# A change to a kernel

A Trainium2 kernel in raw Bass. Each change is traced through the code before it is run; then its result is given, and at the end why.

## The inputs

From the reference program:

~~~python
D_MODEL = 1024
BATCH = 1
SEQ = 512
DEPTH = 1
MEM_LEN = 256
A_HEADS = 8
A_HEAD_DIM = 64
A_WIDTH = A_HEADS * A_HEAD_DIM
MOBA_BLOCK = 256
MOBA_TOPK = 3
Q_BLOCK = 128
G_HEADS = 4
G_WIDTH = D_MODEL - A_WIDTH
G_HEAD_V = G_WIDTH // G_HEADS
G_KEY_WIDTH = G_WIDTH // 2
G_HEAD_K = G_KEY_WIDTH // G_HEADS
G_GATE_RANK = 16
G_GATE_NORM = 16.0
G_CHUNK = 64
MIX_WIDTH = A_WIDTH + G_WIDTH
IN_SPLITS = (A_WIDTH, A_WIDTH, A_WIDTH, G_KEY_WIDTH, G_KEY_WIDTH, G_WIDTH, G_GATE_RANK, G_WIDTH)
IN_COLS = 3 * A_WIDTH + 2 * G_KEY_WIDTH + G_WIDTH + G_GATE_RANK + G_WIDTH
X_HEADS = 4
X_HEAD_DIM = D_MODEL // X_HEADS
D_FF = 4 * D_MODEL
RP_BUCKETS = 32
RP_MAX_DIST = 128
EPS = 1e-6
GMLP_WIDTH = 512
GMLP_GROUPS = 4
GMLP_GROUP_DIM = GMLP_WIDTH // GMLP_GROUPS
CHUNK = 128
ATTN_PATTERNS = ((128, 1), (512, 4), (2048, 16))
N_ATTN_GROUPS = len(ATTN_PATTERNS)
HEADS_PER_GROUP = 4
HEAD_DIM = 128
ATTN_GROUP_WIDTH = HEADS_PER_GROUP * HEAD_DIM
ROPE_DIM = HEAD_DIM // 4
def setup_inputs(seed=0):
    out = dict(first_inputs(seed))
    for name, value in second_inputs(seed + 1).items():
        if name != "x":
            out[name + "_2"] = value
    return out
def setup_inputs(seed=0):
    import zlib
    import numpy as np
    out = dict(_drawn_inputs(seed))
    spreads = {}
    factors = {'norm_xattn': 8.0,
     'norm_mem': 6.001,
     'b_gate_2': 8.0,
     'ln_v_bias_2': 5.854,
     'norm_mlp': 3.855}
    for name, (base, spread) in spreads.items():
        noise = np.random.default_rng([zlib.crc32(name.encode()), seed]).standard_normal(out[name].shape)
        drawn = base * np.exp(spread * noise) if base else spread * noise
        out[name] = __import__('jax').numpy.asarray(drawn.astype(out[name].dtype))
    for name, factor in factors.items():
        out[name] = (out[name] * factor).astype(out[name].dtype)
    return out
~~~

## The kernel

This version passes the check below. Parts that the changes do not touch are left out, as marked.

~~~python
import math
from contextlib import ExitStack
from itertools import chain
import numpy as np
import concourse.bass as bass
from concourse import mybir
F32 = mybir.dt.float32
F32R = mybir.dt.float32r
I32 = mybir.dt.int32
ACT = mybir.ActivationFunctionType
ALU = mybir.AluOpType
AX = mybir.AxisListType
P = 128
T = 512
TT = T // P
D = 1024
KC = D // P
M = 256
# ... lines 19 to 25 left out
B_HEADS, B_DIM = 4, 128
PATTERNS = 3
RADIUS = 64
ROPE_DIM = 32
# ... lines 30 to 74 left out
INTO = ("q1", (0, 0), "q6", "q5", "q7", (0, 1), (1, 0))
# ... lines 76 to 83 left out
        self.kind, self.banks, self.fill = kind, banks, fill
        self.n, self.h, self.p = n, h, p
        self.out, self.major, self.src, self.dst = out, major, src, dst
        self.rows, self.half, self.bank, self.blk, self.mid = rows, half, bank, blk, mid
        self.first, self.splits = first, splits
        self.ready, self.qk_ready, self.after = ready, qk_ready, after
        self.tiles, self.gains, self.chunks, self.row, self.row_n = tiles, gains, chunks, row, row_n
        self.of = of
# ... lines 92 to 95 left out
        self.part, self.sum_a, self.sq = part, sum_a, sq
        self.nth, self.halved, self.mode, self.made = nth, halved, mode, made
# ... lines 98 to 101 left out
class Schedule:
# ... lines 103 to 109 left out
        self.mine, self.coming = [], [self.unit(("first", t)) for t in range(4)]
# ... lines 111 to 127 left out
    def add(self, kind, banks=(), counts=(), **more):
        fields = dict(more)
        for name, n in dict(counts).items():
            fields[name] = self.count(name, n)
        st = Step(kind, list(banks), [self.fill(b) for b in banks], **fields)
        (self.items if self.body is None else self.body).append(st)
        return st
# ... lines 135 to 177 left out
        elif kind in UNITS:
# ... lines 179 to 182 left out
        self.before = (list(self.fills), dict(self.counts), self.group, self.n_units, self.n_raw, self.n_down)
# ... lines 184 to 195 left out
        more = self.turns - 1
# ... lines 197 to 213 left out
        for _ in self.bank_steps(*args, **more):
            pass
    def bank_steps(self, out, major, src, rows=KC, banks=4, halves=1, ready=None, blk=0, mid=None, dst=None, p=None,
             after=None, fused=False, pairs=False, by_tile=False, halved=None, of=None, in_parts=False, banks_at=None):
        g, together = self.group, []
        self.group += 1
        self.mine = self.coming
# ... lines 221 to 281 left out
        for _ in steps:
# ... lines 283 to 285 left out
    def products(self, dst, first=False):
        g = self.group
        self.group += 1
        self.mine = self.coming
# ... lines 290 to 293 left out
        place = {u.slot: j for j, u in enumerate(self.mine)}
        ends = []
        squared = self.count("sq", 0)
        sums = self.add("sums", counts={"sum_a": 4}, sq=squared, held=self.count("lo_a", 0)).sum_a
        held = self.count("lo_a", 7)
        for j in range(7):
# ... lines 300 to 302 left out
            for u in self.coming:
                after = place.get(u.slot, -1)
                if after + 1 == j:
                    splits.append(self.split_of(u, [ends[after]] if after >= 0 else [(3, self.fills_of(3))]))
            ends.append((bank + 1, self.cell(self.fills[bank + 1] + 1, ("bank", bank + 1))))
            yield self.add("product", banks, n=j, dst=dst, first=first, splits=splits,
                           units=[self.placed(self.mine[j])], held=held, of=ends, sum_a=sums, sq=squared)
        self.last_bank = 5
def at(count, turn, plus=0):
    value, growth = count
    if turn is None or growth == 0:
        return value + plus
    assert value + plus > 0
# ... lines 316 to 326 stand in the diff
    s.applied, s.scaled_at, s.rstd_at, s.gained = [None] * TT, [None] * TT, {}, {}
    s.turned, s.added = {}, {}
    def go(steps, n):
        for _ in range(n):
            next(steps, None)
    def scale_rms(src, tt, at_):
        if at_ == "evac":
            at_ = ready()
        return s.add("scale_rms", src=src, n=tt, ready=at_)
    def scale_by(src, tt):
        st = s.add("scale", counts={"rstd": 1, "xn": 1}, src=src, n=tt)
        if tt == 0:
            s.scaled = st.xn
    def scale(src, tt, at_):
        scale_rms(src, tt, at_)
        scale_by(src, tt)
    def transposed(tiles, gains, dst, src, of=None):
        chunks = [4, 5, 6, 7, 0, 1, 2, 3] if src == "mix" else list(range(KC))
        st = s.add("turn", range(KC), {"hi": KC}, tiles=tiles, gains=gains, dst=dst, src=src, chunks=chunks,
                   ready=all_out() if src == "mix" else None, of=of)
        return [(chunks.index(c), st.fill[chunks.index(c)], 1) for c in range(KC)]
    def norm(gain, dst, tiles=TT, of=None):
# ... lines 349 to 358 left out
    def moments(mode, tt, yg=None):
        st = s.add("moments", (), {"rstd": 1}, mode=mode, n=tt, yg=yg, mean=s.added["mix" if mode == "mix" else (mode, tt)])
# ... lines 361 to 364 left out
        st = s.add("apply", (), counts, mode=mode, n=tt, rstd=[s.rstd_at[mode, tt], 0],
                   made=None if from_psum else [s.gained[mode, tt], 0], ready=s.gained[mode, tt] if from_psum else None)
# ... lines 367 to 371 left out
        st = s.add("again", (), {"rstd": 1, "sq_sum": 2}, n=tt, xrows=s.applied[tt], mean=s.added["again", tt])
        s.rstd_at["again", tt] = st.rstd[0]
    def gain(tt):
        st = s.add("gain", (), {"xn": 2}, n=tt, rstd=[s.rstd_at["again", tt], 0])
# ... lines 376 to 378 left out
        st = s.add("turn2", (b, b + 1), mode=mode, n=tt, xn=s.scaled_at[tt])
# ... lines 380 to 397 left out
    def filled_by(st):
        return [(b, f, 1) for b, f in zip(st.banks, st.fill)]
    def run_mlp(dst, after_last, last):
        def up(after=None):
# ... lines 402 to 405 left out
        sums = s.count("sum_a", 4)
# ... lines 407 to 412 left out
        for _ in range(2):
# ... lines 414 to 417 left out
        up(after="fold")
        after_last()
        steps = s.bank_steps("add", "tok", "parts", rows=4, halves=2, dst=dst)
# ... lines 421 to 424 left out
        last(s.bank_steps("add", "tok", "act", rows=4, halves=2, dst=dst, by_tile=True))
# ... lines 426 to 463 left out
    def weights(p):
        turned_p.append(s.add("sa_t", SCORES, n=p, held=s.count("shares_t", 2)))
# ... lines 466 to 468 left out
        st = s.add("mem_turn", banks, {"hi": len(chunks)}, chunks=chunks, xn=s.scaled)
# ... lines 470 to 492 left out
    st = s.add("og_turn", (4, 5, 6, 7), {"hi": 4})
# ... lines 494 to 514 left out
    xo = s.ahead(s.bank_steps("add", "tok", "mid", dst="x", blk=0, in_parts=True))
# ... lines 516 to 530 left out
    tile_by_tile(s.bank_steps("add", "tok", "mid", dst="x", blk=1), lambda tt: scale("x", tt, "evac"))
# ... lines 532 to 536 left out
        for dst in ("q", "k"):
# ... lines 538 to 558 left out
        of = []
# ... lines 560 to 567 left out
        go(s.project0, 4)
    s.gemm("up", "T", "act", ready=act_ready, pairs=True)
    run_mlp("x", lambda: s.add("load2", ready=all_out()), first_end)
    go(s.project0, 16)
# ... lines 572 to 579 stand in the diff
            go(steps, 1)
            t = s.add("bt_t", t_banks, h=h, p=p, ready=filled_by(qk))
            early = p > 0 and h + 1 < B_HEADS
            if early:
# ... lines 584 to 590 stand in the diff
        s.add("stats", p=p, ready=all_out())
    attended, v_done = all_out(), ready()
    steps = s.bank_steps("u", "T", "act")
    go(steps, 1)
# ... lines 595 to 606 left out
    s.add("ybsplit", counts={"hi": 1}, ready=filled_by(ya))
    for n in range(2, 4):
        s.gemm("gate", "T", "act", blk=n)
    s.gemm("bra", "T", "mid", rows=4, halves=2, mid=0, ready=filled_by(ya))
    s.gemm("merge", "T", "mid", rows=4, halves=2, mid=1, after="yb")
    merged_ready = [(b, count, half - 1) for half in range(2) for b, count, _ in ready()]
# ... lines 613 to 619 left out
        st = next(steps)
# ... lines 621 to 636 left out
    of = []
# ... lines 638 to 654 left out
def two_blocks(nc, a, out):
    s = make_schedule()
    with ExitStack() as ctx:
# ... lines 658 to 689 left out
        ident = const("ident", [P])
        cols = const("cols", [NCOLS])
        row = const("row", [D])
# ... lines 693 to 711 left out
        band = const("band", [3 * P])
# ... lines 713 to 757 left out
        p_x = [place(f"p_x{h}", spot(n)[0], [TT, M], skip=spot(n)[1] * KB) for h, n in enumerate((0, 1, 0, 3))]
        pt_x = [place(f"pt_x{h}", spot(h)[0], [MT, T], skip=(spot(h)[1] + 8) * KB) for h in range(X_HEADS)]
        sq = place("sq", "v", [4, T])
        s1, s2, s3, s4 = (place(name, "u", [2, 2 * P], skip=2 * n * KB) for n, name in enumerate(("s1", "s2", "s3", "s4")))
# ... lines 762 to 767 left out
        top_, low_ = slice(0, 2 * P), slice(2 * P, T)
        parts = (sq[:, 0:2, top_], sq[:, 2:4, top_], s2[:], s1[:], s3[:], s4[:], sq[:, 2:4, low_])
        part_sums = (0, 0, 3, 1, 2, 4, 0)
        sums = {dst: place(f"sums_{dst}", where, [4, 2, 512]) for dst, where in (("x", "y"), ("y", "x"))}
        sums_of = {dst: {f"q{n}": sums[dst][:, k] for k, n in enumerate((1, 6, 5, 7))} for dst in "xy"}
        slot = lambda name, n, shape, skip=0: place(name, *(("y", shape, F32, 8 * KB * n + skip) if n < 2 else
                                                           ("uv"[n - 2], shape, F32, skip) if n < 4 else
# ... lines 775 to 781 stand in the diff
        pt_band, pt_own = slot("pt_band", 4, [n_band], 8 * n_band), slot("pt_own", 4, [n_own], 8 * n_own)
        pt_b = lambda st: pt_band if st.p == 0 else pt_own
        v_b = slot("v_b", 3, [TT, 4 * P])
        u_b = [slot(f"u_b{p}", (0, 5, 1)[p], [B_HEADS, T]) for p in range(PATTERNS)]
# ... lines 786 to 794 left out
        psum = ctx.enter_context(nc.psum_tensor("banks", [P, 8, 512], F32))
        bias_dram = nc.dram_tensor("bias_dram", [A_HEADS, REL], F32).ap()
        skew_dram = nc.dram_tensor("skew_dram", [A_HEADS, P, REL], F32).ap()
        stat_dram = nc.dram_tensor("stat_dram", [PATTERNS, T, B_HEADS * 2], F32).ap()
        x_dram = nc.dram_tensor("x_dram", [P, TT * D], F32).ap()
        share_dram = nc.dram_tensor("share_dram", [PATTERNS, T * B_HEADS], F32).ap()
        bank_done = [sem(f"bank_done{b}") for b in range(8)]
        bank_free = [sem(f"bank_free{b}") for b in range(8)]
# ... lines 803 to 918 left out
        def blocks_of(p):
            return BAND if p == 0 else OWN
        block = ctx.enter_context(nc.Block())
        @block.sync
        def _(sp):
            sp.dma_start(ident[:], a["ident"]).then_inc(cols_in, 16)
# ... lines 925 to 927 left out
            for t in range(4):
                sp.dma_start(w_first[:, t, :], a["weights"][t]).then_inc(first_in[t], 16)
            def load(kind, slot, tile, free, turn):
                wait(sp, lo_w, at(free, turn))
                t = at(tile, turn)
                src = a["weights"][t] if isinstance(t, int) else a["weights"][bass.ds(t, 1)].rearrange("o p w -> p (o w)")
                if kind == "raw":
                    sp.dma_start(w_raw[:, slot, :], src).then_inc(raw_in[slot], 16)
                else:
                    sp.dma_start(w_down[:, slot, :], src).then_inc(down_in[slot], 16)
# ... lines 938 to 966 left out
        def _(pe):
# ... lines 968 to 975 left out
            def begin(bank, count, turn):
                wait(pe, bank_free[bank], at(count, turn))
# ... lines 978 to 1054 left out
            def handle(st, turn):
# ... lines 1056 to 1063 left out
                elif k == "turn2":
                    src = h_tok if st.mode == "final" else y
# ... lines 1066 to 1082 left out
                elif k == "turn":
                    for n, tt in [(n, tt) for tt in range(st.tiles) for n in range(KC)]:
# ... lines 1085 to 1089 left out
                        if n == 0 and st.of in (None, "opening"):
                            pe.wait_ge(xn_made, at(st.src, turn, tt + 1))
# ... lines 1092 to 1201 left out
                elif k == "sa_t":
                    for n in range(2 * len(CAUSAL)):
# ... lines 1204 to 1207 left out
                        if n % 4 == 0:
                            begin(b, st.fill[n // 4], turn)
                        mm = pe.transpose(psum[:, b, n % 4 * P:n % 4 * P + P], p_a[(2 * st.n + head) % 4][:, block * P:block * P + P], ident[:])
                        if n % 4 == 3:
                            mm.then_inc(bank_done[b], 1)
                elif k == "sa_pv":
                    b = st.banks[0]
                    begin(b, st.fill[0], turn)
                    wait_ready(pe, st.ready, turn)
                    for i in range(TT):
                        for j in range(i + 1):
                            n = CAUSAL.index((i, j))
# ... lines 1220 to 1224 left out
                elif k == "bt_t":
                    blocks, src = blocks_of(st.p), p_b(st)
                    wait_ready(pe, st.ready, turn)
                    for n in range(len(blocks)):
# ... lines 1229 to 1235 stand in the diff
                    if st.ready is not None:
                        wait_ready(pe, st.ready, turn)
                    for n in range(2):
                        b = st.banks[n]
                        begin(b, st.fill[n], turn)
# ... lines 1241 to 1245 left out
                elif k == "ca_t":
                    pe.wait_ge(px_made, st.h + 1)
                    for mt in range(MT):
                        b = st.banks[mt]
                        begin(b, st.fill[mt], turn)
                        for tt in range(TT):
                            mm = pe.transpose(psum[:, b, tt * P:tt * P + P], p_x[st.h][:, tt, mt * P:mt * P + P], ident[:])
                        mm.then_inc(bank_done[b], 1)
                elif k == "ca_pv":
                    wait_ready(pe, st.ready, turn)
                    for e in range(2):
                        b = st.banks[e]
                        begin(b, st.fill[e], turn)
                        at_e = st.h * X_DIM + e * P
                        for mt in range(MT):
                            mm = pe.matmul(psum[:, b, :], vx[:, mt, at_e:at_e + P], pt_x[st.h][:, mt, :],
                                           start=(mt == 0), stop=(mt == MT - 1))
                        mm.then_inc(bank_done[b], 1)
                elif k == "bt_qk":
# ... lines 1265 to 1278 stand in the diff
                        begin(b, st.fill[0], turn)
                        for i in range(TT):
                            mm = pe.matmul(psum[:, b, i * P:i * P + P], q_b[:, st.h, i * P:i * P + P],
# ... lines 1282 to 1297 stand in the diff
                    for g in range(4):
                        begin(SIDE[g], st.fill[g], turn)
                        for c in range(TT):
                            mm = pe.matmul(psum[:, SIDE[g], c * P:c * P + P], vt[:, c, g * P:g * P + P], ws_t[:, g, :],
# ... lines 1302 to 1306 left out
        def _(act):
            step = [0]
            def then(ins):
                step[0] += 1
                ins.then_inc(act_step, 1)
                act.wait_ge(act_step, step[0])
            def split(st, turn):
                for n, slot, kind, raw, load, free in st.splits:
# ... lines 1315 to 1319 left out
                    elif kind in ("b11", "b21", "b22"):
                        act.wait_ge(down_in[("b11", "b12", "b21", "b22").index(kind)], at([16 * load[0], 16 * load[1]], turn, 16))
                    else:
                        act.wait_ge(sum_w, at([4 * load[0], 4 * load[1]], turn, ("t1", "t2", "t3", "t4").index(kind) + 1))
                    act.activation(w_hi[:, slot, :], landed(kind, raw), ACT.Copy).then_inc(hi_w, 1)
            def part_hi(st, j, turn):
                if part_sums[j]:
                    act.wait_ge(sum_a, at(st.sum_a, turn, part_sums[j]))
                act.activation(a_hi[:, j], parts[j], ACT.Copy).then_inc(hi_a, 1)
            def tables():
                act.preload_act_table_set("natural_log_exp_and_others")
            def rms(slot, width, signal):
                then(act.activation(lnv[:, slot], sumsq[:, slot], ACT.Ln, bias=eps[:, 0:1], scale=1.0 / width))
                act.activation(rstd[:, slot], lnv[:, slot], ACT.Exp, scale=-0.5).then_inc(signal, 1)
            def gemm(st, turn):
# ... lines 1335 to 1339 left out
                if plain is not None and plain[3]:
                    filled()
                    act.activation(plain[0], plain[1], ACT.Copy, scale=plain[2]).then_inc(bank_free[b], 1)
# ... lines 1343 to 1353 left out
                elif st.out == "up":
                    filled()
                    wait(act, lo_a, at(st.part, turn))
# ... lines 1357 to 1381 left out
                elif st.out == "merge":
                    act.wait_ge(merged, at(st.merged, turn, 1))
                    act.activation(act_hi[:, 4 * st.half + b, :], gate[st.half][:, b, :], ACT.Copy).then_inc(hi_made, 1)
            def handle(st, turn):
                k = st.kind
                if k == "start":
                    split(st, turn)
                    if st.n == 1:
                        act.wait_ge(glr_in, 16)
                        act.wait_ge(pad_made, 3)
                        act.activation(g_hi[:, :, 0:G_RANK], g_raw[:], ACT.Copy).then_inc(glr_hi, 1)
# ... lines 1393 to 1402 left out
                elif k == "whole":
                    act.wait_ge(sq_made, at(st.sq, turn))
                    act.wait_ge(lo_a, at(st.held, turn))
                    if st.dst == "parts":
                        act.activation(a_hi[:, 2], sq[:, 0:2, low_], ACT.Copy).then_inc(hi_a, 1)
                    else:
                        for c in range(4):
                            act.activation(act_hi[:, c, :], sq[:, c, :], ACT.Copy).then_inc(hi_a, 1)
# ... lines 1411 to 1416 left out
                elif k == "scale_rms":
                    src, junk = (mem, memn) if st.src == "mem" else (x, y)
# ... lines 1419 to 1431 left out
                elif k == "square":
                    tt, part = st.n, slice(512 * st.half, 512 * st.half + 512)
# ... lines 1434 to 1444 left out
                elif k == "moments":
# ... lines 1446 to 1455 left out
                    act.activation(one(rstd, 0), one(lnv, 0), ACT.Exp, scale=-0.5).then_inc(rstd_made, 1)
                elif k == "row2":
                    then(act.activation(lnv[:, 4:8], sumsq[:, 0:4], ACT.Ln, bias=eps[:, 0:1]))
                    act.activation(rstd[:, 4:8], lnv[:, 4:8], ACT.Exp, scale=-0.5).then_inc(rstd_made, 1)
                elif k == "again":
                    tt = st.n
                    halves = [sumsq[:, tt:tt + 1], sumsq[:, 12 + tt:13 + tt]]
                    for half in range(2):
                        act.wait_ge(x_rows, at(st.xrows, turn, half + 1))
                        part = slice(512 * half, 512 * half + 512)
# ... lines 1466 to 1470 left out
                    act.activation(rstd[:, 4 + tt:5 + tt], lnv[:, 4 + tt:5 + tt], ACT.Exp, scale=-0.5).then_inc(rstd_made, 1)
                elif k == "turned":
# ... lines 1473 to 1475 left out
                    act.activation(act_hi[:, 4 * g:4 * g + 4, st.n * P:st.n * P + P], psum[:, b, :].rearrange("q (c t) -> q c t", c=4),
                                   ACT.Copy).then_inc(hi_made, 1)
                elif k == "turn":
                    act.wait_ge(cols_in, 32)
                    for n_c, c in enumerate(st.chunks):
                        b, n = n_c, P * st.tiles
                        wait(act, bank_done[b], at(st.fill[n_c], turn, 1))
                        act.activation(act_hi[:, c, :], psum[:, b, 0:n], ACT.Copy, scale=col(st.gains[c], c)).then_inc(hi_made, 1)
                elif k == "gate":
# ... lines 1485 to 1492 left out
                    act.activation(ex_g[:], ex_g[:], ACT.Exp, scale=1.0 / G_NORM).then_inc(lev_exp, 1)
                elif k == "level":
                    n = st.n + 2 if st.n < len(LEVELS) else 1
                    if n < len(LEVELS):
                        act.wait_ge(lev_diff, 2 * n + 2)
                        act.activation(ex_g[:], ex_g[:], ACT.Exp, scale=1.0 / G_NORM).then_inc(lev_exp, 1)
                elif k == "farprep":
# ... lines 1500 to 1504 left out
                    act.activation(k_far[:], k_far[:], ACT.Exp, scale=1.0 / G_NORM).then_inc(far_exp, 1)
                elif k == "far":
                    for n in range(0, len(PAIRS), 2):
                        b = SIDE[n % 4]
                        act.wait_ge(bank_done[b], at(st.fill[n], turn, 1))
                        act.activation(a_far[:, n % 2, n - n % 2:n - n % 2 + 2].rearrange("q t c i -> q (t c i)"), psum[:, b, :], ACT.Copy).then_inc(bank_free[b], 1)
# ... lines 1511 to 1518 left out
                elif k == "mem_turn":
                    act.wait_ge(cols_in, 32)
                    for n, c in enumerate(st.chunks):
                        b = st.banks[n // 2]
                        act.wait_ge(bank_done[b], at(st.fill[n // 2], turn, 1))
                        act.activation(mem_hi[:, c, :], psum[:, b, n % 2 * M:n % 2 * M + M], ACT.Copy, scale=col("norm_mem", c)).then_inc(hi_made, 1)
                elif k == "og_turn":
                    for c, b in enumerate(st.banks):
                        act.wait_ge(bank_done[b], at(st.fill[c], turn, 1))
                    for c, b in enumerate(st.banks):
                        act.activation(mid_hi[1][:, c, :], psum[:, b, :], ACT.Copy, scale=col("g_norm")).then_inc(hi_made, 1)
                elif k == "sa_qk":
                    for head, i, bank, c0, upto in ((0, 3, 0, 0, 1), (1, 3, 2, 0, 2), (0, 2, 1, 0, 4), (0, 0, 1, 3 * P, 4),
# ... lines 1532 to 1534 left out
                        ins = act.activation(p_a[h % 4][:, n * P:(n + i + 1) * P], psum[:, b, c0:c0 + P * (i + 1)], ACT.Exp,
                                             bias=nmax[:, h, i:i + 1], accum_out=den[:, h, i:i + 1])
                        if i == 3 or c0 > 0:
                            ins.then_inc(bank_free[b], 1)
                elif k == "sa_t":
                    for g, b in enumerate(st.banks):
                        act.wait_ge(bank_done[b], at(st.fill[g], turn, 1))
                        act.activation(pt_a[:, 512 * g:512 * g + 512], psum[:, b, :], ACT.Copy).then_inc(bank_free[b], 1)
                elif k == "sa_pv":
                    act.wait_ge(bank_done[2], at(st.fill[0], turn, 1))
                    act.activation(mid_hi[0][:, st.n, :], psum[:, 2, :], ACT.Copy).then_inc(hi_made, 1)
                elif k == "bt_t":
                    dst = pt_b(st)
                    n = len(blocks_of(st.p))
                    for part in range(0, (n + 3) // 4, 2):
                        w, b = min(4, n - 4 * part) * P, st.banks[part]
                        act.wait_ge(bank_done[b], at(st.fill[part], turn, 1))
                        act.activation(dst[:, 4 * part * P:4 * part * P + w], psum[:, b, 0:w], ACT.Copy).then_inc(bank_free[b], 1)
                elif k == "ca_qk":
                    act.wait_ge(smax, at(st.smax, turn, 1))
                    for tt in range(TT):
                        b = st.banks[tt // 2]
                        ins = act.activation(p_x[st.h][:, tt, :], psum[:, b, tt % 2 * M:tt % 2 * M + M], ACT.Exp,
                                             bias=nmax[:, st.h, tt:tt + 1], scale=rstd[:, tt:tt + 1], accum_out=den[:, st.h, tt:tt + 1])
                        if tt % 2:
                            ins.then_inc(bank_free[b], 1)
                elif k == "ca_t":
                    b = st.banks[0]
                    act.wait_ge(bank_done[b], at(st.fill[0], turn, 1))
                    act.activation(pt_x[st.h][:, 0, :], psum[:, b, :], ACT.Copy).then_inc(bank_free[b], 1)
                elif k == "ca_pv":
                    for e in range(2):
                        b, c = st.banks[e], 2 * st.h + e
# ... lines 1568 to 1586 stand in the diff
                    act.wait_ge(joint_diff, 1)
                    act.activation(ex[:], ex[:], ACT.Exp, scale=B_DIM ** -0.5).then_inc(joint_exp, 1)
                elif k == "lnv":
                    tables()
                    act.wait_ge(vn_stats, 1)
                    then(act.activation(lnv[:, 0:TT], vmean[:, :, 1], ACT.Ln, bias=eps[:, 0:1]))
                    act.activation(rstd[:, 0:TT], lnv[:, 0:TT], ACT.Exp, scale=-0.5).then_inc(rstd_made, 1)
                elif k == "ya":
                    act.wait_ge(merged, at(st.merged, turn, 1))
                    act.activation(mid_hi[0][:, st.n, :], ya_sum[:, st.n % 2, :], ACT.Copy).then_inc(hi_made, 1)
                elif k == "ybsplit":
                    act.wait_ge(yb_sum, 1)
                    wait_ready(act, st.ready, turn)
                    act.activation(mid_hi[1][:], u_b[0][:], ACT.Copy).then_inc(hi_made, 1)
# ... lines 1601 to 1604 left out
        def _(dve):
            step = [0]
            def then(ins):
                step[0] += 1
                ins.then_inc(dve_step, 1)
                dve.wait_ge(dve_step, step[0])
# ... lines 1611 to 1615 left out
            def fold(st):
# ... lines 1617 to 1631 left out
                dve.wait_ge(fold_made, "xy".index(st.dst) + 1)
            def gemm(st, turn):
# ... lines 1634 to 1646 left out
                elif st.out == "add":
# ... lines 1648 to 1652 left out
                    part = dst[:, st.nth, col0:col0 + 512]
                    dve.tensor_tensor(part, psum[:, b, :], part, ALU.add).then_inc(bank_free[b], 1)
# ... lines 1655 to 1676 left out
            def handle(st, turn):
# ... lines 1678 to 1687 left out
                elif k == "product":
                    dst = {"x": x, "y": y}[st.dst]
                    for t, b in enumerate(st.banks):
# ... lines 1691 to 1694 left out
                        if kept:
                            part = sums_of[st.dst][INTO[st.n]][:, t, :]
                        else:
                            rows, cols = INTO[st.n]
                            part = dst[:, 2 * rows + t, 512 * cols:512 * cols + 512]
                        if st.first and (kept or st.dst == "y"):
                            dve.tensor_copy(part, psum[:, b, :]).then_inc(bank_free[b], 1)
                        else:
                            dve.tensor_tensor(part, psum[:, b, :], part, ALU.add).then_inc(bank_free[b], 1)
# ... lines 1704 to 1709 left out
                elif k == "scale":
                    src, dst = (mem, memn) if st.src == "mem" else (x, y)
                    tt = st.n
                    dve.wait_ge(rstd_made, at(st.rstd, turn, 1))
                    dve.tensor_scalar(dst[:, tt, :], src[:, tt, :], rstd[:, tt:tt + 1], None, ALU.mult).then_inc(xn_made, 1)
                elif k == "square" and st.half == 1:
                    wait_ready(dve, st.ready, turn)
                    dve.wait_ge(row_in, 16 * st.row_n)
                    src = x if st.mode == "final" else y
                    dve.tensor_tensor(gained[st.mode][:, st.n, 512:D], src[:, st.n, 512:D], row[:, 512:D], ALU.mult).then_inc(xg_last, 1)
                    dve.wait_ge(xg_last, at(st.made, turn, 1))
                elif k == "apply":
# ... lines 1722 to 1731 left out
                    elif st.mode == "mix":
                        dve.wait_ge(x_rows, TT)
                        for half in range(2):
                            part = slice(512 * half, 512 * half + 512)
# ... lines 1736 to 1738 left out
                    else:
                        dve.wait_ge(x_again, 16)
                        for half in range(2):
                            part = slice(512 * half, 512 * half + 512)
# ... lines 1743 to 1749 left out
                elif k == "gain":
# ... lines 1751 to 1753 left out
                    for half in range(2):
                        part = slice(512 * half, 512 * half + 512)
                        dve.scalar_tensor_tensor(y[:, tt, part], x[:, tt, part], rstd[:, 4 + tt:5 + tt], row3[:, part], ALU.mult, ALU.mult
                                                 ).then_inc(xn_made, 1)
                elif k == "lowered":
# ... lines 1759 to 1761 left out
                    part = (slice(None), slice(4 * g, 4 * g + 4), slice(st.n * P, st.n * P + P))
# ... lines 1763 to 1774 left out
                elif k == "gate":
                    for pair in range(2):
                        dve.wait_ge(gate_abs, pair + 1)
                        ins = dve.tensor_scalar(lev[0][:, pair, :], psum[:, 5 + pair, :], col("b_gate", pair), 0.0, ALU.add, ALU.min)
                        ins.then_inc(bank_free[5 + pair], 1)
# ... lines 1780 to 1783 left out
                    for pair in range(2):
                        for tt in range(TT):
                            part = slice(tt * P, tt * P + P)
                            ins = dve.tensor_tensor_scan(cum[:, pair, part], lev[0][:, pair, part], lev[0][:, pair, part], 0.0,
                                                         ALU.add, ALU.bypass)
                        ins.then_inc(cum_made, 1)
# ... lines 1790 to 1814 left out
                elif k == "farprep":
                    dve.wait_ge(cum_made, 2)
                    for pair in range(2):
                        for tt in range(TT):
                            part = slice(tt * P, tt * P + P)
# ... lines 1820 to 1850 left out
                elif k == "mem_turn":
                    for n, c in enumerate(st.chunks):
# ... lines 1853 to 1855 left out
                        ins = dve.scalar_tensor_tensor(mem_lo[:, c, :], psum[:, b, n % 2 * M:n % 2 * M + M], col("norm_mem", c), mem_hi[:, c, :],
                                                       ALU.mult, ALU.subtract)
                        if n % 2 == 1:
                            ins.then_inc(bank_free[b], 1)
# ... lines 1860 to 1864 left out
                elif k == "sa_qk":
                    if st.n == 0:
                        dve.wait_ge(near_in, 16)
                    for head, i, bank, c0 in ((0, 3, 0, 0), (1, 3, 2, 0), (0, 2, 1, 0), (0, 0, 1, 3 * P), (1, 2, 3, 0), (1, 0, 3, 3 * P)):
# ... lines 1869 to 1872 left out
                        dve.tensor_reduce(nmax[:, h, i:i + 1], psum[:, b, c0:end], AX.X, ALU.max, negate=True).then_inc(smax, 1)
                    b, both = st.banks[4], slice(2 * st.n, 2 * st.n + 2)
                    dve.wait_ge(bank_done[b], at(st.fill[4], turn, 1))
                    pair = psum[:, b, :].rearrange("q (h k) -> q h k", h=2)
                    then(dve.tensor_tensor(pair, pair, near[:, both, :], ALU.add))
                    dve.tensor_reduce(nmax[:, both, 1], pair, AX.X, ALU.max, negate=True).then_inc(smax, 1)
                elif k == "sa_scale":
                    both = slice(2 * st.n, 2 * st.n + 2)
                    wait_ready(dve, st.ready, turn)
                    then(dve.reciprocal(rden[:, both, :], den[:, both, :]))
                    for h in (2 * st.n, 2 * st.n + 1):
                        for i in range(TT):
                            n = CAUSAL.index((i, 0))
                            part = p_a[h % 4][:, n * P:(n + i + 1) * P]
                            ins = dve.tensor_scalar(part, part, rden[:, h, i:i + 1], None, ALU.mult)
                        ins.then_inc(shares_made, 1)
                elif k == "sa_pv":
                    dve.wait_ge(hi_made, at(st.hi, turn, 1))
                    dve.tensor_tensor(mid_lo[0][:, st.n, :], psum[:, 2, :], mid_hi[0][:, st.n, :], ALU.subtract).then_inc(bank_free[2], 1)
                elif k == "bt_t":
                    dst = pt_b(st)
# ... lines 1894 to 1900 stand in the diff
                    b = st.banks[0]
                    dve.tensor_reduce(nmax[:, st.h, :], psum[:, b:b + 2, :].rearrange("q b (t m) -> q (b t) m", t=2), AX.X, ALU.max,
                                      negate=True).then_inc(max_x, 1)
                    dve.wait_ge(max_x, at(st.nmax, turn, 1))
# ... lines 1905 to 1920 left out
                elif k == "rope":
# ... lines 1922 to 1928 left out
                    for h in range(B_HEADS):
                        rows = slice(ROPE_DIM * h, ROPE_DIM * h + ROPE_DIM)
                        ins = dve.tensor_tensor(per_pattern(qk_b[st.dst][st.p][0:ROPE_DIM, h, :], st.p), natural(pack[rows, :], st.p),
                                                natural(turned[rows, :], st.p), ALU.add)
                    ins.then_inc(roped, 1)
                elif k == "bt_qk":
# ... lines 1935 to 1946 stand in the diff
                        dve.wait_ge(bank_done[b], at(st.fill[0], turn, 1))
                        v = psum[:, b, :].rearrange("q (t k) -> q t k", t=TT)
                        mask = band[:, P:2 * P] if st.p == 1 else own[:]
                        then(dve.tensor_tensor(v, v, over(mask, TT), ALU.add))
                        ins = dve.tensor_reduce(mden[:, st.p, :, st.h, 0], v, AX.X, ALU.max, negate=True)
                    then(ins)
                    dve.tensor_scalar(nbias[:, st.h, :], mden[:, st.p, :, st.h, 0], B_DIM ** -0.5, None, ALU.mult).then_inc(smax, 1)
                elif k == "joint":
                    dve.wait_ge(nat_in, 16)
                    low, d_ = nat[:, :, :, :, 0], nat[:, :, :, :, 1]
                    then(dve.tensor_tensor(least[:], low[:, 0], low[:, 1], ALU.min))
                    then(dve.tensor_tensor(least[:], least[:], low[:, 2], ALU.min))
                    for p in range(PATTERNS):
                        ins = dve.tensor_tensor(ex[:, p], least[:], low[:, p], ALU.subtract)
                    ins.then_inc(joint_diff, 1)
                    dve.wait_ge(joint_exp, 1)
                    for p in range(PATTERNS):
                        ins = dve.tensor_tensor(zd[:, p], ex[:, p], d_[:, p], ALU.mult)
                    then(ins)
# ... lines 1966 to 1968 left out
                    for p in range(PATTERNS):
                        ins = dve.tensor_tensor(share[:, p], ex[:, p], zd[:, 0], ALU.mult)
                    ins.then_inc(share_made, 1)
                elif k == "ybsum":
                    wait_ready(dve, st.ready, turn)
                    for p in (1, 2):
                        dve.wait_ge(wide_in[p], 16)
                        then(dve.tensor_tensor(u_b[p][:], u_b[p][:], wide[p][:].rearrange("q t h -> q h t"), ALU.mult))
                    then(dve.tensor_tensor(u_b[1][:], u_b[1][:], u_b[2][:], ALU.add))
                    dve.wait_ge(yb_first, 1)
                    dve.tensor_tensor(u_b[0][:], u_b[0][:], u_b[1][:], ALU.add).then_inc(yb_sum, 1)
                elif k == "lnv":
                    for tt in range(TT):
                        wait_ready(dve, st.ready[tt:tt + 1], turn)
                        ins = dve.bn_stats(vstat[:, tt, :], vt[:, tt, :])
                    then(ins)
                    for tt in range(TT):
                        ins = dve.bn_aggr(vmean[:, tt, :], vstat[:, tt, :])
                    ins.then_inc(vn_stats, 1)
# ... lines 1988 to 2003 left out
                elif k == "ybsplit":
                    dve.wait_ge(hi_made, at(st.hi, turn, 1))
                    dve.tensor_tensor(mid_lo[1][:], u_b[0][:], mid_hi[1][:], ALU.subtract).then_inc(yb_split, 1)
# ... lines 2007 to 2009 left out
        def _(pool):
# ... lines 2011 to 2015 left out
            def load_row(parts):
                for name, c0, n in parts:
                    pool.dma_start(row[:, c0:c0 + n], a[name].partition_broadcast(P)).then_inc(row_in, 16)
# ... lines 2019 to 2021 left out
            def handle(st, turn):
# ... lines 2023 to 2082 left out
                elif k == "load2":
# ... lines 2084 to 2087 left out
                    pool.dma_start(band[:], a["band"]).then_inc(b2_in, 16)
# ... lines 2089 to 2098 left out
                elif k == "square" and st.half == 0:
# ... lines 2100 to 2103 left out
                    src = x if st.mode == "final" else y
                    pool.tensor_tensor(gained[st.mode][:, st.n, 0:512], src[:, st.n, 0:512], row[:, 0:512], ALU.mult).then_inc(xg_first, 1)
# ... lines 2106 to 2128 left out
                elif k == "ybsum":
                    pool.wait_ge(wide_in[0], 16)
                    wait_ready(pool, st.ready, turn)
                    pool.tensor_tensor(u_b[0][:], u_b[0][:], wide[0][:].rearrange("q t h -> q h t"), ALU.mult).then_inc(yb_first, 1)
                elif k == "stats":
                    wait_ready(pool, st.ready, turn)
                    src, dst = mden[:, st.p].rearrange("q t h s -> q t (h s)"), stat_dram[st.p]
                    if st.p == 0:
                        pool.dma_start(dst.rearrange("(t q) v -> q t v", t=TT), src).then_inc(stat_out, 16)
                    else:
                        pool.dma_start(dst.rearrange("(m r) v -> m r v", r=4), src).then_inc(stat_out, 16)
# ... lines 2140 to 2148 left out
            def level(n, st):
# ... lines 2150 to 2152 left out
                q_, k_ = view(qk_g[:, 0:2, :]), view(qk_g[:, 2:4, :])
# ... lines 2154 to 2197 left out
    tiles = []
    for name, r0, rows, c0, n in GROUPS:
# ... lines 2200 to 2205 left out
    a["weights"] = np.concatenate(tiles)
# ... lines 2207 to 2226 left out
~~~

## The check

Each version is built for the chip and then run in the instruction-level simulator with its race detector on. The run must end, and the outputs must be finite and agree with the reference within bounds. A version can fail by a data race, a semaphore race, a deadlock, NaN or inf, wrong values, a read of memory that it has not written, or a refusal by the build. The simulator fills memory that was never written with NaN and refuses most reads of bytes that still belong to an earlier tile.

## Change 1, to the kernel above

~~~diff
--- before.py
+++ after.py
@@ -316,11 +316,12 @@
     return turn * growth + (value + plus)
 SIDE = (4, 5, 6, 7)
 CAUSAL = [(i, k) for i in range(TT) for k in range(i + 1)]
-BAND = [(i, k) for i in range(TT) for k in range(max(0, i - 1), min(TT, i + 2))]
+BAND = [(n // 2, (n + 1) // 2) for n in range(2 * TT - 1)]
 OWN = [(i, i) for i in range(TT)]
 SCORES = (3, 4, 5, 6, 7)
 SCORE_PLACES = [(0, 3, 0, 0), (1, 3, 2, 0), (0, 2, 1, 0), (1, 2, 3, 0), (0, 1, 4, 0), (1, 0, 3, 3 * P), (0, 0, 1, 3 * P), (1, 1, 4, 2 * P)]
-BAND_PLACES = [(1, 0, 0, True), (2, 1, 0, True), (0, 2, 0, False), (3, 2, 2 * P, True)]
+WINDOW = 2 * P
+BAND_PLACES = [(0, RADIUS, WINDOW - RADIUS), (1, 0, WINDOW), (2, 0, WINDOW), (3, 0, WINDOW - RADIUS)]
 PAIRS = [(j, i) for i in range(TT) for j in range(i)]
 def make_schedule():
     s = Schedule()
@@ -572,8 +573,8 @@
     for p in range(PATTERNS):
         s.gemm("v2", "tok", "act", p=p)
         v_ready, mine = ready(), roped[0]
-        qk_banks = lambda h: (4, 5, 6) if p == 0 else (4 + h % 2,)
-        t_banks = (4, 5, 6) if p == 0 else (6,)
+        qk_banks = lambda h: (4, 5) if p == 0 else (4 + h % 2,)
+        t_banks = (4, 5) if p == 0 else (6,)
         steps = project(p + 1) if p + 1 < PATTERNS else s.bank_steps("v", "tok", "act")
         qk = s.add("bt_qk", qk_banks(0), {"smax": 1}, h=0, p=p, roped=mine)
         for h in range(B_HEADS):
@@ -584,7 +585,7 @@
                 qk = s.add("bt_qk", qk_banks(h + 1), {"smax": 1}, h=h + 1, p=p, roped=mine)
             if p + 1 < PATTERNS:
                 go(steps, 1)
-            s.add("bt_pv", (7,), h=h, p=p, ready=filled_by(t) + (v_ready if h == 0 else []))
+            s.add("bt_pv", (6, 7) if p == 0 else (7,), h=h, p=p, ready=filled_by(t) + (v_ready if h == 0 else []))
             if not early and h + 1 < B_HEADS:
                 qk = s.add("bt_qk", qk_banks(h + 1), {"smax": 1}, h=h + 1, p=p, roped=mine)
         go(steps, 16)
@@ -775,7 +776,7 @@
                                                            ("mid", shape, F32, 8 * KB * (n - 4) + skip)))
         qk_b = {"q": [slot(f"q_b{p}", (6, 1, 6)[p], [B_HEADS, T]) for p in range(PATTERNS)],
                 "k": [slot(f"k_b{p}", (7, 2, 7)[p], [B_HEADS, T]) for p in range(PATTERNS)]}
-        n_band, n_own = len(BAND) * P, len(OWN) * P
+        n_band, n_own = TT * WINDOW, len(OWN) * P
         p_band = [slot(f"p_band{n}", 4, [n_band], n * 4 * n_band) for n in range(2)]
         p_own = [slot(f"p_own{n}", 4, [n_own], n * 4 * n_own) for n in range(2)]
         p_b = lambda st: (p_band if st.p == 0 else p_own)[st.h % 2]
@@ -1229,7 +1230,8 @@
                         b = st.banks[n // 4]
                         if n % 4 == 0:
                             begin(b, st.fill[n // 4], turn)
-                        mm = pe.transpose(psum[:, b, n % 4 * P:n % 4 * P + P], src[:, n * P:n * P + P], ident[:])
+                        c0 = n * P + (RADIUS if st.p == 0 else 0)
+                        mm = pe.transpose(psum[:, b, n % 4 * P:n % 4 * P + P], src[:, c0:c0 + P], ident[:])
                         if n % 4 == 3 or n == len(blocks) - 1:
                             mm.then_inc(bank_done[b], 1)
                 elif k == "ca_qk":
@@ -1265,14 +1267,14 @@
                     pe.wait_ge(roped, at(st.roped, turn, 1))
                     q_b, k_b = qk_b["q"][st.p], qk_b["k"][st.p]
                     if st.p == 0:
-                        for i, n, c0, ends in BAND_PLACES:
-                            b = st.banks[n]
-                            if c0 == 0:
-                                begin(b, st.fill[n], turn)
-                            ks = [kt for q_, kt in BAND if q_ == i]
-                            mm = pe.matmul(psum[:, b, c0:c0 + P * len(ks)], q_b[:, st.h, i * P:i * P + P],
-                                           k_b[:, st.h, ks[0] * P:(ks[-1] + 1) * P], start=True, stop=True)
-                            if ends:
+                        for i, lo, w in BAND_PLACES:
+                            b = st.banks[i // 2]
+                            if i % 2 == 0:
+                                begin(b, st.fill[i // 2], turn)
+                            c0, k0 = i % 2 * WINDOW + lo, i * P - RADIUS + lo
+                            mm = pe.matmul(psum[:, b, c0:c0 + w], q_b[:, st.h, i * P:i * P + P], k_b[:, st.h, k0:k0 + w],
+                                           start=True, stop=True)
+                            if i % 2 == 1:
                                 mm.then_inc(bank_done[b], 1)
                     else:
                         b = st.banks[0]
@@ -1282,16 +1284,26 @@
                                            k_b[:, st.h, i * P:i * P + P], start=True, stop=True)
                         mm.then_inc(bank_done[b], 1)
                 elif k == "bt_pv":
-                    begin(7, st.fill[0], turn)
+                    for b, fill in zip(st.banks, st.fill):
+                        begin(b, fill, turn)
                     wait_ready(pe, st.ready, turn)
-                    blocks = blocks_of(st.p)
-                    for i in range(TT):
-                        ks = [kt for q_, kt in blocks if q_ == i]
-                        for kt in ks:
-                            n = blocks.index((i, kt))
-                            mm = pe.matmul(psum[:, 7, i * P:i * P + P], v_b[:, kt, st.h * P:st.h * P + P],
-                                           pt_b(st)[:, n * P:n * P + P], start=(kt == ks[0]), stop=(kt == ks[-1]))
-                    mm.then_inc(bank_done[7], 1)
+                    mine = slice(st.h * P, st.h * P + P)
+                    if st.p == 0:
+                        spot_of = lambda i: psum[:, st.banks[i % 2], i // 2 * P:i // 2 * P + P]
+                        weights = lambda n: pt_band[:, n * P:n * P + P]
+                        for i in range(TT):
+                            mm = pe.matmul(spot_of(i), v_b[:, i, mine], weights(2 * i), start=True, stop=False)
+                            if i == 0:
+                                continue
+                            for rows, here, there in ((slice(0, RADIUS), i - 1, i), (slice(RADIUS, P), i, i - 1)):
+                                mm = pe.matmul(spot_of(here), v_b[rows, there, mine], weights(2 * i - 1)[rows], start=False,
+                                               stop=here < i or i == TT - 1)
+                                if i == TT - 1:
+                                    mm.then_inc(bank_done[st.banks[here % 2]], 1)
+                    else:
+                        for i in range(TT):
+                            mm = pe.matmul(psum[:, 7, i * P:i * P + P], v_b[:, i, mine], pt_own[:, i * P:i * P + P], start=True, stop=True)
+                        mm.then_inc(bank_done[7], 1)
                 elif k == "spatial":
                     pe.wait_ge(ws_in, 32)
                     pe.wait_ge(vn_made, TT)
@@ -1568,19 +1580,26 @@
                         act.wait_ge(bank_done[b], at(st.fill[e], turn, 1))
                         act.activation(mid_hi[c // 4][:, c % 4, :], psum[:, b, :], ACT.Copy).then_inc(hi_made, 1)
                 elif k == "bt_qk":
-                    blocks = blocks_of(st.p)
                     act.wait_ge(smax, at(st.smax, turn, 1))
-                    places = BAND_PLACES if st.p == 0 else [(i, 0, i * P, i == TT - 1) for i in range(TT)]
-                    for i, b_n, c0, ends in places:
-                        ks = [n for n, (q_, _) in enumerate(blocks) if q_ == i]
-                        w, b = len(ks) * P, st.banks[b_n]
-                        ins = act.activation(p_b(st)[:, ks[0] * P:ks[0] * P + w], psum[:, b, c0:c0 + w], ACT.Exp,
+                    for i in range(TT):
+                        if st.p == 0:
+                            _, lo, w = BAND_PLACES[i]
+                            b, c0, p0, ends = st.banks[i // 2], i % 2 * WINDOW + lo, i * WINDOW + lo, i % 2 == 1
+                        else:
+                            b, c0, p0, w, ends = st.banks[0], i * P, i * P, P, i == TT - 1
+                        ins = act.activation(p_b(st)[:, p0:p0 + w], psum[:, b, c0:c0 + w], ACT.Exp,
                                              bias=nbias[:, st.h, i:i + 1], scale=B_DIM ** -0.5,
                                              accum_out=mden[:, st.p, i, st.h, 1:2])
                         if ends:
                             ins.then_inc(bank_free[b], 1)
                 elif k == "bt_pv":
-                    act.wait_ge(bank_done[7], at(st.fill[0], turn, 1))
+                    for b, fill in zip(st.banks, st.fill):
+                        act.wait_ge(bank_done[b], at(fill, turn, 1))
+                    if st.p == 0:
+                        for side, b in enumerate(st.banks):
+                            act.activation(u_b[0][:, st.h, :].rearrange("q (j s t) -> q s j t", s=2, t=P)[:, side],
+                                           psum[:, b, 0:2 * P].rearrange("q (j t) -> q j t", j=2), ACT.Copy).then_inc(bank_free[b], 1)
+                        return
                     act.activation(natural(u_b[st.p][:, st.h, :], st.p), per_pattern(psum[:, 7, :], st.p), ACT.Copy
                                    ).then_inc(bank_free[7], 1)
                 elif k == "joint":
@@ -1894,7 +1913,7 @@
                     if st.p == 0:
                         b = st.banks[1]
                         dve.wait_ge(bank_done[b], at(st.fill[1], turn, 1))
-                        dve.tensor_copy(dst[:, 4 * P:8 * P], psum[:, b, :]).then_inc(bank_free[b], 1)
+                        dve.tensor_copy(dst[:, 4 * P:7 * P], psum[:, b, 0:3 * P]).then_inc(bank_free[b], 1)
                 elif k == "ca_qk":
                     for n in range(2):
                         dve.wait_ge(bank_done[st.banks[n]], at(st.fill[n], turn, 1))
@@ -1935,12 +1954,11 @@
                     if st.p == 0 and st.h == 0:
                         dve.wait_ge(x_rows, TT)
                     if st.p == 0:
-                        for i, b_n, c0, _ in BAND_PLACES:
-                            b, w = st.banks[b_n], P * len([1 for q_, _ in BAND if q_ == i])
-                            dve.wait_ge(bank_done[b], at(st.fill[b_n], turn, 1))
-                            m0 = P if i == 0 else 0
+                        for i, lo, w in BAND_PLACES:
+                            b, c0 = st.banks[i // 2], i % 2 * WINDOW + lo
+                            dve.wait_ge(bank_done[b], at(st.fill[i // 2], turn, 1))
                             rows = psum[:, b, c0:c0 + w]
-                            then(dve.tensor_tensor(rows, rows, band[:, m0:m0 + w], ALU.add))
+                            then(dve.tensor_tensor(rows, rows, band[:, P - RADIUS + lo:P - RADIUS + lo + w], ALU.add))
                             ins = dve.tensor_reduce(mden[:, st.p, i, st.h, 0:1], rows, AX.X, ALU.max, negate=True)
                     else:
                         b = st.banks[0]
~~~

### Trace

1. The hunks in order:
- Constants: `BAND` shrinks from 10 to 7 pairs, `WINDOW` = 256, and `BAND_PLACES` becomes (tile, lo, width).
- Schedule: pattern 0 `bt_qk` and `bt_t` use banks (4, 5).
- Schedule: pattern 0 `bt_pv` uses banks (6, 7).
- Storage: `n_band` goes from 1280 to 1024, which moves `p_band1` and `pt_band`.
- PE `bt_t`: source columns shift by 64 for pattern 0.
- PE `bt_qk`: one 256- or 192-column product per tile.
- PE `bt_pv`: 128-row products plus 64-row halves, in two banks.
- ACT `bt_qk` and `bt_pv`: new columns, two bank reads, a `return`.
- DVE `bt_t`: copies 3 blocks. DVE `bt_qk`: new mask columns.

2. Does the narrower window lose a key? Tile i has queries 0..127 and now sees key offsets from -64 to 191. Query 0 needs -64..64 and query 127 needs 63..191, even with radius 64 inclusive. The union is exactly -64..191. The edges: i=0 has lo=64, w=192, so `k0 = 0 - 64 + 64 = 0` and keys 0..191. i=1 has k0=64, keys 64..319. i=3 has k0=320, w=192, keys 320..511. No column leaves the 512-wide row, and the cut columns at the ends are keys that do not exist.

3. Is the mask aligned? The old slice started at band column 0 for key offset -128 (and at P for i=0, offset 0), so column c means offset c-128. The new start is `P - RADIUS + lo` = 64+lo, meaning offset -64+lo, the offset of k0. For i=1 it is 64..319, for i=0 128..319 and for i=3 64..255, all inside `const("band", [3 * P])`. Aligned.

4. Score banks: i=0 writes bank 4 columns 64..255, i=1 columns 256..511; bank 5 takes i=2 at 0..255 and i=3 at 256..447. All fit 512 columns. `begin` runs at i=0 and i=2, `bank_done` at i=1 and i=3. The second `start=True` in a bank clears bits, not data (the Trainium skill, PSUM), and tile i=0 is already complete, so it survives. DVE waits `bank_done[b]` for the bank before its add, and ACT waits `smax`, which comes after `then(ins)` and the `nbias` write. ACT frees each bank once, at i%2==1. DVE and ACT touch only written columns.

5. Does the transpose read unwritten shares? ACT writes `p_band` at `i * WINDOW + lo`: 64..255, 256..511, 512..767, 768..959. `bt_t` reads `c0 = n*128 + 64` for n=0..6: first 64..191, middle n=3 448..575, last 832..959. The union 64..959 is exactly what is written. `ready=filled_by(qk)` waits for the freeing of both banks 4 and 5, hence all four exponentials.

6. What is in each block? n=2i covers tile i columns 64..191, keys iP..iP+127: the own block. n=2i-1 covers columns 256i-64..256i+63. Its first 64 are tile i-1 local 192..255, keys iP..iP+63. Its last 64 are tile i local 0..63, keys iP-64..iP-1. After transposition, partitions 0..63 hold queries of tile i-1 against rows 0..63 of key tile i; partitions 64..127 hold queries of tile i against rows 64..127 of key tile i-1. The code uses `(slice(0, RADIUS), i - 1, i)` and `(slice(RADIUS, P), i, i - 1)` as (rows, here, there), with `v_b[rows, there, mine]`. Both halves agree.

7. Transposed fills: n=0 begins bank 4, n=4 begins bank 5; done at n=3 and n=6. ACT: `range(0, (7+3)//4, 2)` is only part 0, w=512, bank 4. DVE copies bank 5 columns 0..383, the three blocks written, to `dst[:, 4P:7P]`. One free per fill. The `pv` reads reach block 6, columns 768..895, all written. Its `ready` is `filled_by(t)`, both banks.

8. Accumulation bits in `bt_pv`, since `start=True` clears a whole bank. Bank 6 holds tiles 0 and 2, bank 7 tiles 1 and 3.
- i=0: tile 0 starts in 6.
- i=1: tile 1 starts in 7; tile 0 adds in 6 and stops; tile 1 adds in 7.
- i=2: tile 2 starts in 6, tile 0 being finished; tile 1 adds in 7 and stops; tile 2 adds in 6.
- i=3: tile 3 starts in 7, tile 1 being finished; tile 2 adds in 6 with its bits still set, stops, increments `bank_done[6]`; tile 3 adds, stops, increments `bank_done[7]`.
No start falls inside an open group of its bank. The suspicion closes on `st.banks[i % 2]`.

9. Do 64-row products at different row tiles collide? The skill's PSUM page says writes from different row tiles may not meet in one bank. Rows 0..63 go to bank (i-1)%2 and rows 64..127 to bank i%2, different banks. The next 0..63 product that targets the latter bank comes after a full 128-row product, which needs the rows of both; matmuls complete in program order (TensorE page). Operand starts: `v_b` and weights both begin at partition 0 or both at 64, a legal row position. Outputs start at partition 0 with 128 partitions, so no quadrant is part-written.

10. ACT evacuation: it waits `bank_done` of both banks. Destination `"q (j s t) -> q s j t"` with s=2, t=128 gives tile 2j+s; the source is bank s, column block j, matching `spot_of` with i%2 and i//2. Shapes are [128, 2, 128] on both sides. Each activation frees its own bank. The direct order replaces `natural`/`per_pattern` for pattern 0, which has dilation 1; the `"(t q) v"` stat view agrees. The bodies of those helpers are left out. The `return` skips anything after the branch chain in `handle`; the printed tail has only further `elif`s, the few closing lines being left out.

11. Storage in the mid region: `p_band` at 0 and 4096, `pt_band` at 8192..12287 bytes, smaller than before. It overlaps `u_b[1]` (slot 5, 8192..16383). That is first written by ACT in pattern 1 after `bank_done[7]`, which follows the pattern 0 products on PE; the DVE part of `pt_band` was awaited by those products. `p_own` (0..4095) is written after `smax` of a PE product later than the transpose of head 2. `pt_own` (4096..6143) lies in `p_band1`, last read by the head 3 transpose, and ACT writes it after a later `bank_done`. Ordered.

12. Single `pt_band` across heads: transposes of head h+1 follow `bt_pv` of h on PE, and ACT and DVE copy only after `bank_done`, so the old products are complete.

13. Could bank 6 deadlock? `add` takes a fill for every bank in the tuple and `begin` waits per bank. Pattern 0 frees 6 and 7 once each; patterns 1 and 2 keep `bt_t` in 6 and `bt_pv` in 7. The counts follow the schedule. Other users of 6 or 7 in the left-out projections go through the same counters.

14. Nothing found breaks. The riskiest access is the interleaved accumulation over two shared banks, closed by `st.banks[i % 2]`: every group ends before its bank is started again. The results should differ only by fp32 rounding. The forecast is a pass, with residual doubt in the left-out helpers.

Verdict before the run: it passes the check (chance of passing: 92 in 100).

### Result

The version failed with a data race.

~~~text
PsumBankConflict: PSUM bank conflict (core 0): PE WRITE(banks) and the earlier PE WRITE(banks) both use PSUM bank 7, partitions 0-31, and nothing orders them: the earlier instruction is PE instruction #4037 and engine PE is only synchronized with PE instructions through #4009. PSUM collision: two Tensor Engine matmuls from different row tiles (stationary operands at SBUF partitions 64 and 0, tiling mode 64x128) write the same PSUM bank quadrant (partitions 0-127 and 0-127) without ordering. The PE array runs different row tiles of one tiling mode concurrently; on trn2 this is NRT error 1004 (PSUM_COLLISION) at 4 or more fp32 columns per matmul and silently wrong sums at 1-2 columns.
Prior Instruction I-5177 :  PE Matmult out=[dt.float32@banks_set+3584:[[4096, 128], [1, 128]]] in=[dt.float32@pt_band_159_set+65664:[[1024, 64], [1, 128]], dt.float32@v_b_161_set+131072:[[2048, 64], [1, 128]]] start_tensor_calc=False stop_tensor_calc=False tile_size=(64, 128) tile_position=(64, 0) 
Current Instruction I-5179 :  PE Matmult out=[dt.float32@banks_set+3584:[[4096, 128], [1, 128]]] in=[dt.float32@pt_band_159_set+384:[[1024, 64], [1, 128]], dt.float32@v_b_161_set+1024:[[2048, 64], [1, 128]]] start_tensor_calc=False stop_tensor_calc=True tile_size=(64, 128) tile_position=(0, 0) 
~~~

## Trying a fix

Prior I-5177 is the second half product of i=1: operands at partition 64, output 3584 = 7 * 512, tile 1 in bank 7. Current I-5179 is the first half product of i=2: operands at partition 0, same output. The full product between them writes bank 6 and supplies no wait, so step 9's appeal to completion order does not order two row tiles. The added `for rows, here, there` loop set this off. Bank 6 has the same slip at i=2 (tile 2 from rows 64 after tile 0 from rows 0), and both banks have it again at i=3. A repair must make PE wait, before the halves of i=2 and i=3, for both halves of the previous i. A counter raised by the rows-64 product does so. Swapping banks cannot, because each middle tile sums both row tiles.

~~~diff
--- before.py
+++ after.py
@@ -802,4 +802,5 @@
         bank_done = [sem(f"bank_done{b}") for b in range(8)]
         bank_free = [sem(f"bank_free{b}") for b in range(8)]
+        halves_done = sem("halves_done")
         raw_in = [sem(f"raw_in{n}") for n in range(RAW)]
         first_in = [sem(f"first_in{n}") for n in range(4)]
@@ -1296,4 +1297,6 @@
                             if i == 0:
                                 continue
+                            if i > 1:
+                                pe.wait_ge(halves_done, 2 * st.h + i - 1)
                             for rows, here, there in ((slice(0, RADIUS), i - 1, i), (slice(RADIUS, P), i, i - 1)):
                                 mm = pe.matmul(spot_of(here), v_b[rows, there, mine], weights(2 * i - 1)[rows], start=False,
@@ -1301,4 +1304,6 @@
                                 if i == TT - 1:
                                     mm.then_inc(bank_done[st.banks[here % 2]], 1)
+                            if i < TT - 1:
+                                mm.then_inc(halves_done, 1)
                     else:
                         for i in range(TT):
~~~

Each pattern 0 head raises `halves_done` twice, after i=1 and i=2, and waits for 2h+1 and 2h+2, both raised by earlier PE products, so no deadlock arises. Both halves of one i use different banks, and matmuls complete in order, so one increment covers the pair. The next head is ordered through `bank_free`. The risks are one more semaphore against the 256 on the core, of which some are reserved, and a later fault in storage or values that the race hid. Chance of passing: 86 in 100.

The patched version passed the check.

The run confirms that waiting on `halves_done` orders the two row positions in both banks; no chip ran it. The patch cures the fault and keeps the whole change. "A repair must make PE wait" is too strong: a separate bank for each row position, with the two sums added at evacuation, would need no such wait. No other printed place needs mending.

## Why change 1 failed

The deciding rule stands on the Trainium skill's PSUM page and in the message: different row tiles may not write one bank at the same time, and software must supply the synchronization. Before the change, every product in `bt_pv` took all 128 rows of `v_b`, so no 64-row tile existed to collide. On a chip, row tiles running together at this width would raise error 1004. Whether the intervening full-array product keeps this pair apart on silicon was not run.

The trace in hindsight. Step 9 went wrong. It raised exactly this question and closed it with "The next 0..63 product that targets the latter bank comes after a full 128-row product, which needs the rows of both; matmuls complete in program order". That took program order, plus one intervening full product, for synchronization. The TensorE page gives ordered starts and completions, but also says that one matmul's drain overlaps the next one's fill and that row tiles run concurrently.

Walking `here` through the loop, and noting for each bank which row positions reach it, would have shown both positions in both banks with no `wait_ge` between them. The patched version puts that wait in.

Step 14 then named the interleaved accumulation as the riskiest access and closed it by the ending of groups. Step 8's account of the `start` flags holds, but it answers a different question.

To carry over. When a change splits a matmul's contraction into products starting at different SBUF partitions, list every row position that writes each PSUM bank. Require a semaphore wait, an explicit drain, or separate banks or quadrants between writes from different row tiles of one tiling mode, and do not count program order or an intervening full-array matmul as that wait.
